# A change to a kernel

A Trainium2 kernel in raw Bass. Each change is traced through the code before it is run; then its result is given, and at the end why.

## The inputs

From the reference program:

~~~python
D_MODEL = 2048
BATCH = 1
SEQ = 512
DEPTH = 1
CHUNK = 64
SB_BLOCK = 128
N_MEM = 256
D_MIX = D_MODEL
N_GROUPS = 4
GROUP_WIDTH = D_MIX // N_GROUPS
N_GROUP_HEADS = 4
HEAD_DIM = GROUP_WIDTH // N_GROUP_HEADS
GLA_DK = HEAD_DIM // 2
GLA_LOWRANK = 16
GLA_NORMALIZER = 16.0
DN_CONV = 4
ROPE_THETA = 10000.0
N_CROSS_HEADS = 4
CROSS_HEAD_DIM = D_MODEL // N_CROSS_HEADS
D_FF = 4 * D_MODEL
NORM_EPS = 1e-6
RET_COLS = (GROUP_WIDTH, GROUP_WIDTH, GROUP_WIDTH, GROUP_WIDTH)
GLA_COLS = (N_GROUP_HEADS * GLA_DK, N_GROUP_HEADS * GLA_DK, GROUP_WIDTH, GROUP_WIDTH, GLA_LOWRANK)
SB_COLS = (GROUP_WIDTH, GROUP_WIDTH, GROUP_WIDTH)
DN_COLS = (3 * GROUP_WIDTH, GROUP_WIDTH, N_GROUP_HEADS, N_GROUP_HEADS)
IN_SPLITS = RET_COLS + GLA_COLS + SB_COLS + DN_COLS
D_IN = sum(IN_SPLITS)
kernel_name = "hybrid_parallel_group_streaming_encoder"
_drawn_inputs = setup_inputs
def setup_inputs(seed: int = 0) -> dict:
    key = jax.random.key(seed)
    ks = jax.random.split(key, 21)
    f32 = jnp.float32
    nrm = lambda k, shape, scale: jax.random.normal(k, shape, f32) * scale
    gain = lambda k, shape: 1.0 + 0.02 * jax.random.normal(k, shape, f32)
    offset = jax.random.randint(ks[2], (BATCH, 1), 0, 4096, dtype=jnp.int32)
    positions = offset + jnp.arange(SEQ, dtype=jnp.int32)[None, :]
    dt0 = jnp.exp(jax.random.uniform(ks[9], (DEPTH, N_GROUP_HEADS), f32,
                                     minval=math.log(1e-3), maxval=math.log(1e-1)))
    return {
        "x": jax.random.normal(ks[0], (BATCH, SEQ, D_MODEL), f32),
        "mem": jax.random.normal(ks[1], (BATCH, N_MEM, D_MODEL), f32),
        "positions": positions,
        "ln_mix": gain(ks[3], (DEPTH, D_MODEL)),
        "w_in": nrm(ks[4], (DEPTH, D_MODEL, D_IN), D_MODEL ** -0.5),
        "gla_w_up": nrm(ks[5], (DEPTH, GLA_LOWRANK, N_GROUP_HEADS * GLA_DK), GLA_LOWRANK ** -0.5),
        "gla_b_up": nrm(ks[6], (DEPTH, N_GROUP_HEADS * GLA_DK), 0.02),
        "dn_conv_w": nrm(ks[7], (DEPTH, DN_CONV, 3 * GROUP_WIDTH), DN_CONV ** -0.5),
        "dn_a_log": jnp.log(jax.random.uniform(ks[8], (DEPTH, N_GROUP_HEADS), f32, minval=1.0, maxval=16.0)),
        "dn_dt_bias": dt0 + jnp.log(-jnp.expm1(-dt0)),
        "mix_head_norm": gain(ks[10], (DEPTH, D_MIX)),
        "w_mix_out": nrm(ks[11], (DEPTH, D_MIX, D_MODEL), D_MIX ** -0.5),
        "ln_cross": gain(ks[12], (DEPTH, D_MODEL)),
        "ln_mem": gain(ks[13], (DEPTH, D_MODEL)),
        "w_cross_q": nrm(ks[14], (DEPTH, D_MODEL, D_MODEL), D_MODEL ** -0.5),
        "w_cross_kv": nrm(ks[15], (DEPTH, D_MODEL, 2 * D_MODEL), D_MODEL ** -0.5),
        "w_cross_o": nrm(ks[16], (DEPTH, D_MODEL, D_MODEL), D_MODEL ** -0.5),
        "ln_mlp": gain(ks[17], (DEPTH, D_MODEL)),
        "w_mlp_up": nrm(ks[18], (DEPTH, D_MODEL, D_FF), D_MODEL ** -0.5),
        "w_mlp_down": nrm(ks[19], (DEPTH, D_FF, D_MODEL), D_FF ** -0.5),
        "ln_final": gain(ks[20], (D_MODEL,)),
    }
def setup_inputs(seed=0):
    import zlib
    import numpy as np
    out = dict(_drawn_inputs(seed))
    spreads = {}
    factors = {'ln_mix': 2.877,
     'gla_b_up': 8.0,
     'mix_head_norm': 4.556,
     'ln_cross': 8.0,
     'ln_mem': 8.0,
     'ln_mlp': 10.645,
     'ln_final': 8.301}
    for name, (base, spread) in spreads.items():
        noise = np.random.default_rng([zlib.crc32(name.encode()), seed]).standard_normal(out[name].shape)
        drawn = base * np.exp(spread * noise) if base else spread * noise
        out[name] = __import__('jax').numpy.asarray(drawn.astype(out[name].dtype))
    for name, factor in factors.items():
        out[name] = (out[name] * factor).astype(out[name].dtype)
    return out
~~~

## The kernel

This version passes the check below. Parts that the changes do not touch are left out, as marked.

~~~python
import math
from contextlib import ExitStack
import concourse.bass as bass
from concourse import mybir
F32 = mybir.dt.float32
F32R = mybir.dt.float32r
I32 = mybir.dt.int32
ALU = mybir.AluOpType
ACT = mybir.ActivationFunctionType
AX = mybir.AxisListType
P = 128
EPS = 1e-6
# ... lines 13 to 20 left out
    def at(self, d=0):
        return self.outer + (self.n + d)
# ... lines 23 to 33 left out
class Chain:
    def __init__(self, eng, sem):
        self.eng, self.sem, self.count = eng, sem, Count()
    def put(self, ins):
        ins.then_inc(self.sem, 1)
        self.count.step()
    def sync(self):
        self.eng.wait_ge(self.sem, self.count.at())
    def link(self, ins):
        self.put(ins)
        self.sync()
# ... lines 45 to 62 left out
def build(nc, x_cols, mem_cols, positions, w_in, gla_w_up, dn_a_log, dn_dt_bias,
          w_mix_out, w_cross_q, w_cross_kv, w_cross_o, w_small, vec_cols, conv_cols,
          w_mlp_up, w_mlp_down, ln_final, inv_freq, out, park="Internal"):
    D, S = x_cols.shape
# ... lines 67 to 70 left out
    NH = GW // P
    RANK = gla_w_up.shape[1]
    DK = P // 2
    CONV = (conv_cols.shape[1] - 2) // (3 * NH)
    CH = 64
# ... lines 76 to 102 left out
    BETA, DECAY = 32, 64
# ... lines 104 to 115 left out
    with ExitStack() as ctx:
        def alloc(scope):
            return lambda name, shape, dt=F32: scope.enter_context(nc.sbuf_tensor(name, shape, dt))
        on = {name: ctx.enter_context(nc.semaphore(name)) for name in SEMS}
# ... lines 120 to 130 left out
        M = [ctx.enter_context(nc.psum_tensor(f"mix_ps{j}", [P, S], F32)) for j in range(6)]
# ... lines 132 to 140 left out
        sb = alloc(ctx)
# ... lines 142 to 145 left out
        with ExitStack() as scope:
            sb = alloc(scope)
            stage = sb("stage", [P, 2, 6, S])
            rows = sb("rows", [P, S])
# ... lines 150 to 159 left out
        sb = alloc(ctx)
# ... lines 161 to 164 left out
        sb = alloc(ctx)
# ... lines 166 to 178 left out
        sb = alloc(ctx)
# ... lines 180 to 182 left out
        ident = sb("ident", [P, P])
        ones = sb("ones", [P, P])
# ... lines 185 to 190 left out
        rcols = sb("rcols", [P, NT, 2 * NH])
        mix = ctx.enter_context(ExitStack())
        sb = alloc(mix)
# ... lines 194 to 199 stand in the diff
            osq = sb("osq", [P, 4, S])
            sb("mixers_below", [P, 20 * S])
            oacc = sb("oacc", [P, S])
        sb = alloc(mix)
        sq = sb("sq", [P, S])
        nrm = sb("nrm", [P, S])
# ... lines 206 to 211 stand in the diff
            dist = sb("dist", [P, S])
            pos_row = sb("pos_row", [1, S], I32)
            pos_rowf = sb("pos_rowf", [1, S])
            freq_col = sb("freq_col", [P, 1])
            ang = sb("ang", [P, S])
            ret_q = sb("ret_q", [P, S])
            ret_k = sb("ret_k", [P, S])
            ret_t = sb("ret_t", [P, 2, S])
# ... lines 220 to 226 stand in the diff
            dn_dt = sb("dn_dt", [P, S])
            dn_bs = sb("dn_bs", [P, S])
            dn_lt = sb("dn_lt", [P, S])
# ... lines 230 to 279 left out
        sb = alloc(ctx)
# ... lines 281 to 469 left out
        def _(pool):
            chain = Chain(pool, on["pool_chain"])
            pool.dma_start(convs[:], conv_cols).then_inc(on["vec_in"], 16)
            chain.put(nc.gpsimd.memset(ident[:], 0.0))
            chain.put(nc.gpsimd.memset(ones[:], 1.0))
            chain.put(nc.gpsimd.memset(eps_col[:], EPS))
            chain.sync()
            nc.gpsimd.affine_select(out=ident[:], in_=ident[:], compare_op=ALU.not_equal, fill=1.0, base=0,
                                    pattern=[[-1, P]], channel_multiplier=1).then_inc(on["consts"], 1)
            pool.dma_start(cols[DECAY:DECAY + NH, 20:21], dn_a_log.rearrange("a h -> h a")).then_inc(
                on["small_in"], 16)
            pool.dma_start(cols[DECAY:DECAY + NH, 21:22], dn_dt_bias.rearrange("a h -> h a")).then_inc(
                on["small_in"], 16)
            pool.dma_start(gla_up[:], gla_w_up[0]).then_inc(on["up_in"], 16)
            for slot in range(2):
                pool.dma_start(cols[DECAY:DECAY + NH, 24 + slot:25 + slot], dn_a_log.rearrange("a h -> h a")).then_inc(
                    y_parked[slot], 16)
            def triangle(t, sign, base, op):
                chain.link(nc.gpsimd.memset(t, 1.0))
# ... lines 489 to 494 stand in the diff
                nb = P // (2 * h)
                chain.link(nc.gpsimd.memset(lvl_mask[:, n], 0.0))
                upper = lvl_mask[:, n].rearrange("p (b two h) -> p b two h", two=2, h=h)[:, :, 1, :]
                chain.link(nc.gpsimd.memset(upper, 1.0))
                chain.link(nc.gpsimd.affine_select(out=upper, in_=upper, compare_op=ALU.is_ge, fill=0.0, base=0,
                                                   pattern=[[-2 * h, nb], [0, h]], channel_multiplier=1))
                chain.put(nc.gpsimd.affine_select(out=upper, in_=upper, compare_op=ALU.is_ge, fill=0.0, base=h - 1,
# ... lines 502 to 507 stand in the diff
                                      allow_small_or_imprecise_dtypes=True))
            nc.gpsimd.memset(pos_rowf[:], 0.0).then_inc(on["dist_ready"], 1)
            slabs, heads = Count(5), Count()
            def park_y(tile):
                pool.wait_ge(on["heads_done"], heads.at(2))
                slot = heads.first % 2
                pool.dma_start(y_park[bass.ds(tile, 1), :, :].rearrange("a p s -> p a s"),
# ... lines 515 to 519 left out
            with pool.Fori(0, NH // 2) as i:
                slabs.enter(i, 8)
                heads.enter(i, 2)
                for par in range(2):
                    make_gate(stage[:, par, 3])
# ... lines 525 to 558 left out
            def park_kv(ready, base, tiles, dst, i, slot):
                pool.wait_ge(on[ready], i * 2 + (base + slot + 1))
# ... lines 561 to 565 left out
            for hd in range(NH):
# ... lines 567 to 569 left out
                for j in range(NT):
                    d = packed(sb_x, j)[:, 0:P]
                    last = nc.gpsimd.affine_select(out=d, in_=d, compare_op=ALU.is_gt, fill=FAR, base=0,
                                                   pattern=[[1, P]], channel_multiplier=-1)
# ... lines 574 to 581 left out
            def load_y(at, n):
                pool.dma_start(main[:, bass.ds(at, n)], y_park[bass.ds(at, n)].rearrange("k p s -> p k s")).then_inc(
# ... lines 584 to 604 left out
            def sum_squares(park=False, squared=xsq):
                for k in range(KT):
                    if park:
                        pool.wait_ge(on["slab_out"], OUT0 + k + 1)
# ... lines 609 to 612 left out
                    else:
                        pool.wait_ge(on["xacc_ready"], squares.at())
                        ins = nc.gpsimd.tensor_tensor(xacc[:], xacc[:], squared[:, k % 2], ALU.add)
# ... lines 616 to 627 left out
            def sum_hidden(p, buf):
# ... lines 629 to 633 left out
                nc.gpsimd.tensor_tensor(s4, a12, s2, ALU.subtract).then_inc(on["u_summed"], 1)
# ... lines 635 to 661 left out
            pool.wait_ge(on["slab_out"], first_cols)
# ... lines 663 to 670 left out
        def _(pe):
            slabs, act, act_out, heads, levels = Count(), Count(), Count(), Count(), Count()
            mm = nc.tensor.matmul
# ... lines 674 to 677 left out
            def window(mixer=None, n=S, new_act=False, new_mem=False, last_use=False, rows=P):
                slot = slabs.first % 2
                pe.wait_ge(on["slab_lo"], slabs.at(1))
                if slabs.first >= 2:
                    pe.wait_ge(on["slab_out"], slabs.at(-1))
# ... lines 683 to 711 left out
            def norm_sum():
                pe.wait_ge(on["sq_ready"], heads.at(1))
                mm(M[1][:], ones[:], sq[:], start=True, stop=True).then_inc(on["norm_sum"], 1)
# ... lines 715 to 718 left out
            def attend(weights):
                pe.wait_ge(on["vtok_ready"], heads.at(1))
                for j in range(NT):
                    last = mm(M[0][:, j * P:S], vtok[:, j], packed(weights, j), start=j == 0, stop=j == NT - 1)
                last.then_inc(on["o_ready"], 1)
            pe.wait_ge(on["consts"], 1)
            def opening_total():
# ... lines 726 to 728 left out
                mm(M[0][:], ones[:], oacc[:], start=True, stop=True).then_inc(on["opening_pe"], 1)
                yield SEG
            def tables():
                pe.wait_ge(on["opening_dve"], 1)
                pe.wait_ge(on["opening_act"], 1)
                mm(M[0][:], ones[0:1, :], pos_rowf[:], start=True, stop=True).then_inc(on["opening_pe"], 1)
# ... lines 735 to 737 left out
                for n, r in enumerate((BETA, DECAY)):
                    for t in range(NT):
                        last = nc.tensor.transpose(M[1 + n][:, t * NH:(t + 1) * NH], rows[r:r + NH, t * P:(t + 1) * P],
                                                   ident[r:r + NH, r:r + NH])
# ... lines 742 to 750 stand in the diff
                scores(ret_k, ret_q, "ret_scores")
                yield SEG
                pe.wait_ge(on["ret_w"], heads.at(1))
                attend(ret_wt)
                yield HOP
                yield HOP
                yield HOP
                norm_sum()
                heads.step()
                yield SEG
                yield SEG
            def delta_norms(hd):
                for n, t in enumerate((dn_gb, dn_dt)):
                    pe.wait_ge(on["dn_sq"], hd * 2 + (n + 1))
                    mm(M[n][:], ones[:], t[:], start=True, stop=True).then_inc(on["dn_l2"], 1)
# ... lines 766 to 770 left out
                yield SEG
            def delta(par, hd):
                q, k, v = (dn_c[:, t] for t in range(3))
# ... lines 774 to 782 stand in the diff
                yield HOP
                for c in range(NT):
                    mm(tile(M[2], c), tile(k, c), tile(k, c), start=True, stop=True)
                    last = mm(tile(M[3], c), tile(k, c), tile(q, c), start=True, stop=True)
# ... lines 787 to 796 left out
                for n in range(1, 7):
                    pe.wait_ge(on["dn_ct"], hd * 7 + (n + 1))
                    pe.wait_ge(on["dn_x"], hd * 7 + n)
                    for c in range(NT):
                        last = mm(halves_of(tile(M[2], c), n, 0), tile(dn_ctt[:, n % 2], c),
# ... lines 802 to 806 left out
                    for c in range(NT):
# ... lines 808 to 810 left out
                        rows = slice(0, P if n < 6 else P // 2)
# ... lines 812 to 833 left out
                pe.wait_ge(on["dn_inv"], hd * 2 + 4)
                for c in range(NT):
                    if c:
                        pe.wait_ge(on["dn_state"], hd * 3 + c)
                        mm(M[4][:, 0:P], tile(dn_wt, c), dn_st[:], start=True, stop=True).then_inc(on["dn_ws"], 1)
# ... lines 839 to 842 left out
                    if c < NT - 1:
                        mm(M[5][:, 0:P], tile(dn_kdec, c), v_new, start=True, stop=True).then_inc(on["dn_ds"], 1)
# ... lines 845 to 856 left out
            def gla_logits():
                pe.wait_ge(on["up_in"], 16)
                for p in range(2):
                    mm(M[p][:], gla_up[:, p * P:(p + 1) * P], rows[0:RANK, :], start=True, stop=True).then_inc(
                        on["gla_z"], 1)
            def gla(par):
                half = lambda t, hh: t[hh * DK:(hh + 1) * DK]
# ... lines 864 to 929 left out
            def stick(par):
                for hh in range(2):
# ... lines 932 to 934 left out
                    if hd == 2:
                        pe.wait_ge(on["mem_add"], KT)
                        mm(M[1][:, 0:NMEM], ones[:], macc[:], start=True, stop=True).then_inc(on["mem_total"], 1)
                    if hh == 0:
                        pe.wait_ge(on["slab_out"], slabs.at())
# ... lines 940 to 1008 left out
            def total(n):
# ... lines 1010 to 1012 left out
                mm(M[5][:], ones[:], xacc[:], start=True, stop=True).then_inc(on["x_total"], 1)
# ... lines 1014 to 1017 left out
            def keys_window(p, j, hh):
# ... lines 1019 to 1021 left out
                pe.wait_ge(on["slab_out"], slabs.at(-1))
# ... lines 1023 to 1029 left out
            def scores_block(p, j):
# ... lines 1031 to 1035 left out
                pe.wait_ge(on["slab_out"], CQ0 + 2 * NT * p + 2 * (j + 1))
# ... lines 1037 to 1073 left out
            def values_window(h, new_act=False, between=None):
                slot = slabs.first % 2
                pe.wait_ge(on["slab_lo"], slabs.at(1))
                pe.wait_ge(on["slab_out"], slabs.at(-1))
# ... lines 1078 to 1089 left out
            def out_window(j, b, first=False, last_use=False):
                if not first:
                    pe.wait_ge(on["out_added"], j * 4 + (b - 3))
                for i in range(MT * NH):
                    if b == 0:
                        pe.wait_ge(on["slab_out"], j * NH + (CO0 + i // MT + 1))
# ... lines 1096 to 1122 left out
            pe.wait_ge(on["slab_out"], slabs.at())
# ... lines 1124 to 1144 left out
            def product(c, n, q):
# ... lines 1146 to 1150 left out
                pe.wait_ge(on["slab_out"], c * 14 + (SLABS + i - free + 1))
# ... lines 1152 to 1154 left out
                for half in range(2):
                    h = 14 * n + 2 * q + half
                    pe.wait_ge(on["slab_lo"], c * 28 + (SLABS + h + 1))
                    wh, wl = half_w[0][h % 4], half_w[1][h % 4]
                    for t in range(2):
                        for j in range(2):
                            uh, ul = (u_slot[q][:, part, 2 * half + j, t * P:(t + 1) * P] for part in range(2))
                            first, last = half == 0 and j == 0, half == 1 and j == 1
                            mm(bank[:, t], uh, wh[:, j], start=first, stop=False)
                            mm(bank[:, t], ul, wh[:, j], start=False, stop=False)
                            ins = mm(bank[:, t], uh, wl[:, j], start=False, stop=last)
# ... lines 1166 to 1169 left out
                        product(c, n, q)
        @block.scalar
        def _(act):
# ... lines 1173 to 1179 stand in the diff
                act.wait_ge(raw_in[slot], slabs.at(1) * 8 + 8 * slot)
                if nxt >= 2:
                    act.wait_ge(on["slab_mul"], slabs.at())
                fn(w_hi[:, slot], w_raw[:, slot], ACT.Copy).then_inc(on["slab_hi"], 1)
# ... lines 1184 to 1187 left out
            def silu_part(t):
                chain.link(fn(t, t, ACT.Exp, scale=-1.0))
                chain.link(fn(t, t, ACT.Ln, bias=1.0))
                return fn(t, t, ACT.Exp, scale=-1.0)
            def rsqrt(dst, src, scale, eps=True, power=-0.5):
                chain.link(fn(dst, src, ACT.Ln, scale=scale, bias=eps_col[:]))
                return fn(dst, dst, ACT.Exp, scale=power)
            def head_starts():
                act.wait_ge(on["heads_done"], heads.at(1))
            def values(bank):
                act.wait_ge(on["vt_ready"], heads.at(1))
                fn(vtok[:].rearrange("p t s -> p (t s)"), bank[:], ACT.Copy).then_inc(on["vtok_ready"], 1)
# ... lines 1200 to 1214 left out
            fn(small(w_hi), small(w_raw), ACT.Copy).then_inc(on["slab_hi"], 1)
            for q in range(4):
                act.wait_ge(x_in[q], 16)
                for k in range(4 * q, 4 * q + 4):
                    fn(act_hi[:, k], x_t[:, k], ACT.Copy, scale=vecs[:, V_MIX + k:V_MIX + k + 1]).then_inc(on["xg_hi"], 1)
# ... lines 1220 to 1229 left out
            def tables():
# ... lines 1231 to 1238 left out
                chain.link(fn(sq[a], sq[a], ACT.Exp, scale=-1.0))
# ... lines 1240 to 1243 left out
                for h in range(NH):
                    last = fn(ret_dec[:, h], dist[:], ACT.Exp, scale=LOG_GAMMA[h])
                    if h < NH - 1:
                        chain.put(last)
# ... lines 1248 to 1250 left out
                chain.put(fn(sin_t[:], sin_t[:], ACT.Sin))
# ... lines 1252 to 1255 left out
                act.wait_ge(on["opening_pe"], 3)
                for n in range(2):
                    last = fn(rcols[:, :, n * NH:(n + 1) * NH], M[1 + n][:, 0:NT * NH].rearrange("p (t h) -> p t h", h=NH),
# ... lines 1259 to 1274 stand in the diff
                yield SEG
                norm()
                yield SEG
                yield SEG
# ... lines 1279 to 1281 left out
            def delta_squares(hd):
                for n, t in enumerate((dn_gb, dn_dt)):
                    act.wait_ge(on["dn_silu"], hd * 3 + (n + 1))
                    fn(t[:], dn_c[:, n], ACT.Square).then_inc(on["dn_sq"], 1)
            def delta_norms(hd):
                for n, t in enumerate((dn_gb, dn_dt)):
                    act.wait_ge(on["dn_l2"], hd * 2 + (n + 1))
                    rsqrt(t[:], M[n][:], 1.0).then_inc(on["dn_inv"], 1)
            def delta_first():
# ... lines 1291 to 1293 left out
                yield SEG
                delta_norms(0)
                delta_silu(0, 2, dn_temp[2])
                yield SEG
            def delta(hd):
                act.wait_ge(on["bcast_ps"], hd + 1)
                fn(dn_gb[:], M[0][:], ACT.Copy).then_inc(on["dn_gbev"], 1)
                act.wait_ge(on["dn_dd"], hd + 1)
                fn(dn_dt[:], dn_dt[:], ACT.Exp).then_inc(on["dn_dt"], 1)
                act.wait_ge(on["dn_cols"], hd + 1)
                chain.link(fn(dn_cols[:, 0:3].rearrange("p a t -> p (a t)"),
                              dn_cols[:, 4:7].rearrange("p a t -> p (a t)"), ACT.Exp))
                nc.scalar.copy(cols[:, 18:19], cols[:, 17:18]).then_inc(on["dn_colexp"], 1)
                fn(dn_gb[:], dn_gb[:], ACT.Exp).then_inc(on["dn_eg"], 1)
                def take_u(n):
# ... lines 1309 to 1311 left out
                    fn(halves_of(dn_uu[:], n, 0), halves_of(M[2][:], n, 0), ACT.Copy).then_inc(on["dn_uev"], 1)
# ... lines 1313 to 1327 left out
                fn(dn_wt[:], M[3][:], ACT.Copy).then_inc(on["dn_uwev"], 1)
# ... lines 1329 to 1340 left out
            def gla(par):
# ... lines 1342 to 1345 left out
                def decay(n):
                    act.wait_ge(on["gla_d"], par * 9 + n + 1)
                    fn(gla_e[:, n % 2], gla_e[:, n % 2], ACT.Exp, scale=1.0 / 16).then_inc(on["gla_e"], 1)
# ... lines 1349 to 1377 left out
            def stick(par):
                for hh in range(2):
# ... lines 1380 to 1397 left out
                    chain.link(fn(sb_l[:], sb_l[:], ACT.Exp, scale=-1.0))
# ... lines 1399 to 1410 left out
                window(mixer)
            with act.Fori(0, NH // 2) as i:
                slabs.enter(i, 8)
# ... lines 1414 to 1420 stand in the diff
            heads.leave(NH // 2)
            chain.count.leave(NH // 2)
            mixer = delta_first()
            for _ in range(2):
                window(mixer)
            with act.Fori(0, NH // 2) as i:
                slabs.enter(i, 8)
                heads.enter(i, 2)
                chain.count.enter(i, 2 * DN_LINKS)
# ... lines 1430 to 1460 left out
            for k in range(KT):
                wait_free(k)
                fn(act_hi[:, k, 0:NMEM], mem_back[:, k], ACT.Copy, scale=vecs[:, V_MEM + k:V_MEM + k + 1]).then_inc(
# ... lines 1464 to 1472 left out
            def activations(gain=None, free=wait_free):
                for k in range(KT):
                    free(k)
                    yield k
                    scale = {} if gain is None else {"scale": vecs[:, gain + k:gain + k + 1]}
                    fn(act_hi[:, k], main[:, k], ACT.Copy, **scale).then_inc(on["xg_hi"], 1)
# ... lines 1479 to 1485 left out
            def key_hi(p):
                act.wait_ge(kv_loaded[p], 16)
                fn(k_hi[p][:], k_raw[p][:], ACT.Copy).then_inc(on["key_hi"], 1)
# ... lines 1489 to 1502 left out
            def scores_hi(j, hh):
# ... lines 1504 to 1506 left out
                fn(product_part(vo_hi, j, hh), quads(down_ps[3 * (1 - slabs.first % 2)][:]), ACT.Copy).then_inc(
# ... lines 1508 to 1536 left out
            def value_hi(k):
                free_scored(k)
                fn(act_hi[:, k, 0:NMEM], v_raw[:, k], ACT.Copy).then_inc(on["xg_hi"], 1)
            def values_hi(h):
                slabs.step()
                act.wait_ge(on["slab_mul"], slabs.at())
                fn(vo_hi[:, MT * h:MT * (h + 1)], down_ps[3 * (1 - slabs.first % 2)][:], ACT.Copy).then_inc(on["vo_hi"], 1)
                split_hi()
            def turned_hi(i, src):
                fn(pt_part(act_hi, i), halves(src), ACT.Copy).then_inc(on["pt_hi"], 1)
# ... lines 1547 to 1575 left out
            def hidden_square(c, w):
                act.wait_ge(on["slab_out"], slabs.at())
# ... lines 1578 to 1582 left out
            def hidden_hi(c, j):
# ... lines 1584 to 1586 left out
                fn(u_hi[:], ucomb[:, j % 2, 1:], ACT.Copy).then_inc(on["u_hi_done"], 1)
            def up_chunk(c, first=False, last=False):
                for w in range(MC):
# ... lines 1590 to 1594 left out
                    if first and 2 <= w <= NT + 1:
                        for g in (0, 2):
                            act.wait_ge(on["main_turned"], 4 * (w - 2) + g + 1)
                            fn(main[:, 4 * g:4 * g + 4, (w - 2) * P:(w - 1) * P],
                               M[2 + g][:].rearrange("p (k d) -> p k d", d=P), ACT.Copy).then_inc(on["main_even"], 1)
# ... lines 1600 to 1609 left out
            def half_hi(c, h):
                n, q, half = h // 14, h % 14 // 2, h % 2
                whole = c * 2 + (n + 1)
                if q in SUM_AT:
                    act.wait_ge(on["half_sums"], c * 16 + (8 * n + SUM_AT[q] + half + 1))
# ... lines 1615 to 1619 left out
                fn(half_w[0][h % 4][:], source[q][:, 2 * half:2 * half + 2], ACT.Copy).then_inc(on["slab_hi"], 1)
# ... lines 1621 to 1644 left out
            def final_rstd(a, done):
# ... lines 1646 to 1650 left out
                fn(fcols[:, 4, a:a + 2], fcols[:, 4, a:a + 2], ACT.Exp, scale=-0.5).then_inc(on["fin_rstd"], 1)
# ... lines 1652 to 1660 left out
            act.wait_ge(on["slab_out"], done - PROD + 4)
# ... lines 1662 to 1669 left out
            act.wait_ge(on["slab_out"], done - PROD + 5)
# ... lines 1671 to 1677 left out
            act.wait_ge(on["slab_out"], done)
            squares_of(2, 0, left)
            final_rstd(0, 2)
        @block.vector
        def _(dve):
            chain = Chain(dve, on["dve_chain"])
# ... lines 1684 to 1690 stand in the diff
                dve.wait_ge(on["slab_hi"], slabs.at(2))
                tt(w_lo[:, slot], w_raw[:, slot], f32(w_hi[:, slot]), ALU.subtract).then_inc(on["slab_lo"], 1)
            def evict_scaled(dst):
                dve.wait_ge(on["slab_mul"], slabs.at())
                tt(dst, G[(slabs.first - 1) % 2][:], rstd[:], ALU.mult).then_inc(on["slab_out"], 1)
            def window(mixer, dst):
                evict_scaled(dst)
                if mixer is not None:
                    dve.wait_ge(on["slab_out"], slabs.at())
# ... lines 1700 to 1704 left out
            def y_out(tile, slot, hg, gated=True):
                gain = vecs[:, bass.ds(tile + V_HEAD, 1)]
                dve.wait_ge(on["norm_ready"], hg + 1)
                dve.wait_ge(y_parked[slot], hg * 8 + (16 - 8 * slot))
                if gated:
                    chain.link(stt(out=nrm[:], in0=M[0][:], scalar=gain, in1=nrm[:], op0=ALU.mult, op1=ALU.mult))
# ... lines 1711 to 1715 left out
            def clamp_gate(g):
                ts(gtmp[:], g, GATE_FLOOR, None, ALU.max).then_inc(on["gate_clamped"], 1)
# ... lines 1718 to 1728 left out
            tt(small(w_lo), small(w_raw), f32(small(w_hi)), ALU.subtract).then_inc(on["slab_lo"], 1)
            dve.wait_ge(on["special_in"], 32)
            for k in range(KT):
                dve.wait_ge(on["xg_hi"], k + 1)
                stt(out=act_lo[:, k], in0=x_t[:, k], scalar=vecs[:, V_MIX + k:V_MIX + k + 1], in1=f32(act_hi[:, k]),
                    op0=ALU.mult, op1=ALU.subtract).then_inc(on["act_ready"], 1)
# ... lines 1735 to 1744 left out
            def tables():
# ... lines 1746 to 1758 left out
                ts(cos_t[:], cos_t[:], -1.0, math.pi / 2, ALU.mult, ALU.add).then_inc(on["opening_dve"], 1)
# ... lines 1760 to 1766 left out
                chain.put(v.memset(nrm[a, 0::P], 0.0))
                chain.link(stt(out=gtmp[a], in0=gtmp[a], scalar=0.0, in1=sq[a], op0=ALU.max, op1=ALU.add))
                chain.link(ts(gtmp[a], gtmp[a], cols[a, 22:23], -1.0, ALU.mult, ALU.mult))
                v.tensor_tensor_scan(rows[a], nrm[a], gtmp[a], 0.0, ALU.mult, ALU.add).then_inc(on["opening_dve"], 1)
                dve.wait_ge(on["opening_act"], 3)
                chain.link(ts(ret_dec[:], ret_dec[:], P ** -0.5, None, ALU.mult))
                chain.link(v.memset(ret_dec[CH:P, :, 0:CH], 0.0))
# ... lines 1774 to 1779 left out
            def retention(par, hd):
                q, k = stage[:, par, 0], stage[:, par, 1]
                yield HOP
                clamp_gate(stage[:, par, 3])
                dve.wait_ge(on["ret_rot"], hd + 1)
# ... lines 1785 to 1791 stand in the diff
                yield HOP
                dve.wait_ge(on["ret_scores"], hd + 1)
                for j in range(NT):
                    last = tt(packed(ret_wt, j), score_ps(j),
                              ret_dec[:, bass.ds(hd, 1), 0:WID[j]].rearrange("p a s -> p (a s)"), ALU.mult)
                last.then_inc(on["ret_w"], 1)
                yield SEG
                yield HOP
                y_out(hd + Y_RET, par, hd + H_RET)
                yield SEG
                yield HOP
                yield SEG
            def delta_conv(par, hd, t):
                for i in range(CONV - 1, -1, -1):
                    d = CONV - 1 - i
                    w = convs[:, bass.ds(hd + (i * 3 * NH + t * NH), 1)]
                    if d == 0:
                        chain.link(ts(dn_c[:, t], stage[:, par, t], w, None, ALU.mult))
                    else:
                        chain.link(stt(out=dn_c[:, t, d:S], in0=stage[:, par, t, 0:S - d], scalar=w,
                                       in1=dn_c[:, t, d:S], op0=ALU.mult, op1=ALU.add))
                ts(dn_temp[t][:], dn_c[:, t], GATE_FLOOR, None, ALU.max).then_inc(on["dn_clamped"], 1)
# ... lines 1814 to 1817 left out
            def delta_scaled(hd):
                dve.wait_ge(on["dn_silu"], hd * 3 + 3)
                dve.wait_ge(on["dn_inv"], hd * 2 + 1)
# ... lines 1821 to 1828 stand in the diff
                yield SEG
                yield HOP
                delta_conv(0, 0, 2)
                delta_silu(0, (2,))
                delta_scaled(0)
                yield SEG
            def delta(par, hd):
                gcol = rcols[:, :, bass.ds(hd + NH, 1)]
# ... lines 1837 to 1846 stand in the diff
                chain.put(tt(flat3(dn_bs[:]), flat3(M[1][:]), every_tile(tri_strict[:]), ALU.mult))
                dve.wait_ge(on["dn_gbev"], hd + 1)
                chain.link(tt(flat3(dn_dt[:]), flat3(dn_gb[:]), wide(gcol), ALU.subtract))
                ts(dn_dt[:], dn_dt[:], 0.0, None, ALU.min).then_inc(on["dn_dd"], 1)
                g_last = dn_gb[:, P - 1::P].unsqueeze(2)
                v.tensor_copy(col(4), gcol)
                tt(col(5), g_last, gcol, ALU.subtract)
# ... lines 1854 to 1867 left out
                chain.put(tt(flat3(dn_xx[:]), every_tile(ident[:]), flat3(M[4][:]), ALU.subtract))
                ins = tt(flat3(dn_xt[:]), every_tile(ident[:]), flat3(dn_ctt[:, 0]), ALU.subtract)
# ... lines 1870 to 1872 left out
                def take_v(n):
                    dve.wait_ge(on["dn_x"], hd * 7 + n)
                    dve.wait_ge(on["dn_v"], hd * 6 + n)
                    if n < 6:
                        xx = halves_of(dn_xx[:], n, 0)
                        chain.put(tt(xx, xx, halves_of(M[3][:], n, 0), ALU.subtract))
                    rows = slice(0, P if n < 6 else P // 2)
                    xt = halves_of(dn_xt[:], n, 1)[rows]
                    tt(xt, xt, halves_of(M[4][:], n, 1)[rows], ALU.subtract).then_inc(on["dn_x"], 1)
# ... lines 1882 to 1887 stand in the diff
                    take_v(t + 2)
                    delta_conv(1 - par, hd + 1, t)
                yield SEG
# ... lines 1891 to 1896 left out
                clamp_gate(stage[:, par, 3])
                yield SEG
                yield HOP
                for c in range(NT):
                    if c:
                        dve.wait_ge(on["dn_ws"], hd * 3 + c)
                        tt(dn_vn[:], dn_uu[:, c * P:(c + 1) * P], M[4][:, 0:P], ALU.subtract).then_inc(on["dn_vnew"], 1)
# ... lines 1904 to 1927 left out
            def gla(par):
# ... lines 1929 to 1932 left out
                def distances(n):
# ... lines 1934 to 1938 left out
                    tt(e_lo, mid, lo, ALU.subtract).then_inc(on["gla_d"], 1)
# ... lines 1940 to 1995 left out
            def stick(par):
                for hh in range(2):
# ... lines 1998 to 2008 left out
                    tt(sb_m[:], sb_m[:], sb_l[:], ALU.subtract).then_inc(on["sb_lk"], 1)
# ... lines 2010 to 2022 left out
            tt(rows[0:SMALL], G[0][0:SMALL], rstd[0:SMALL], ALU.mult).then_inc(on["slab_out"], 1)
            dve.wait_ge(on["slab_out"], slabs.at())
# ... lines 2025 to 2075 left out
            for k in range(KT):
                dve.wait_ge(on["mem_hi"], k + 1)
                stt(out=act_lo[:, k, 0:NMEM], in0=mem_back[:, k], scalar=vecs[:, V_MEM + k:V_MEM + k + 1],
                    in1=f32(act_hi[:, k, 0:NMEM]), op0=ALU.mult, op1=ALU.subtract).then_inc(
                    on["mem_split"], 1)
            def kv_out(slot):
                dve.wait_ge(on["slab_mul"], slabs.at())
                tt(kv_t[:, slot], G[(slabs.first - 1) % 2][:, 0:NMEM], mem_r[:], ALU.mult).then_inc(on["slab_out"], 1)
# ... lines 2084 to 2109 left out
            def split_activations(gain=None, take_last=None, landed=None, next_slab=True, take_at=KT - 1):
                for k in range(KT):
                    if take_last is not None and k == take_at:
                        take_last()
                    if take_last is not None and k == KT - 1:
                        if landed is None:
                            dve.wait_ge(on["slab_out"], slabs.at())
# ... lines 2117 to 2129 left out
            def add_to_main(m):
                dve.wait_ge(on["slab_mul"], slabs.at())
                tt(main[:, m], main[:, m], G[(slabs.first - 1) % 2][:], ALU.add).then_inc(on["slab_out"], 1)
            def residual(fill):
                for m in range(KT - 1):
                    if m % 4 == 0:
                        dve.wait_ge(main_back[m // 4], 16 * fill)
# ... lines 2137 to 2141 left out
            def key_lo(p):
                dve.wait_ge(on["key_hi"], p + 1)
                tt(k_lo[:], k_raw[p][:], f32(k_hi[p][:]), ALU.subtract).then_inc(on["key_lo"], 1)
            def scores_lo(n, j, hh):
# ... lines 2146 to 2148 left out
                tt(product_part(vo_lo, j, hh), quads(down_ps[3 * (1 - slabs.first % 2)][:]),
                   f32(product_part(vo_hi, j, hh)), ALU.subtract).then_inc(on["slab_out"], 1)
# ... lines 2151 to 2189 left out
            def value_lo(k):
                splits.step()
                dve.wait_ge(on["xg_hi"], KT + splits.n)
                tt(act_lo[:, k, 0:NMEM], v_raw[:, k], f32(act_hi[:, k, 0:NMEM]), ALU.subtract).then_inc(on["act_ready"], 1)
            def values_lo(n):
# ... lines 2195 to 2199 left out
                tt(vo_lo[:, pair], down_ps[3 * (1 - slabs.first % 2)][:], f32(vo_hi[:, pair]), ALU.subtract).then_inc(
                    on["slab_out"], 1)
                split_lo()
            def turned_lo(i, src):
                dve.wait_ge(on["pt_hi"], i + 1)
                tt(pt_part(act_lo, i), halves(src), f32(pt_part(act_hi, i)), ALU.subtract).then_inc(on["pt_ready"], 1)
# ... lines 2206 to 2228 left out
            def hidden_relu(c, w):
# ... lines 2230 to 2232 left out
                stt(out=urelu[w % 2][:], in0=G[(slabs.first - 1) % 2][:], scalar=0.0, in1=rstd[:], op0=ALU.max,
                    op1=ALU.mult).then_inc(on["slab_out"], 1)
            def hidden_lo(c, j):
# ... lines 2236 to 2238 left out
                tt(u_lo[:], ucomb[:, j % 2, 1:], f32(u_hi[:]), ALU.subtract).then_inc(on["u_lo_done"], 1)
# ... lines 2240 to 2266 left out
            def half_lo(c, h):
                q, half = h % 14 // 2, h % 2
                dve.wait_ge(on["slab_hi"], c * 28 + (SLABS + h + 1))
                tt(half_w[1][h % 4][:], source[q][:, 2 * half:2 * half + 2], f32(half_w[0][h % 4][:]),
                   ALU.subtract).then_inc(on["slab_lo"], 1)
            def first_sum(c, n, half):
# ... lines 2273 to 2275 left out
                if past_first(c, n > 0):
                    dve.wait_ge(on["slab_lo"], c * 28 + (14 * n + SLABS - 14 + 3 + half))
                    dve.wait_ge(on["half_sums"], c * 16 + (8 * n - 8 + 4))
                tt(t1[:, cut], b12[:, cut], b11[:, cut], ALU.subtract).then_inc(on["half_sums"], 1)
            def second_sum(c, n, half):
# ... lines 2281 to 2283 left out
                dve.wait_ge(on["slab_lo"], c * 28 + (14 * n + SLABS - 14 + 13 + half))
                tt(t24[:, cut], b22[:, cut], t1[:, cut], ALU.subtract).then_inc(on["half_sums"], 1)
            def third_sum(c, n, half):
                cut = slice(2 * half, 2 * half + 2)
                dve.wait_ge(on["slab_lo"], c * 28 + (14 * n + SLABS - 14 + 11 + half))
                tt(t3[:, cut], b22[:, cut], b12[:, cut], ALU.subtract).then_inc(on["half_sums"], 1)
            def fourth_sum(c, n, half):
# ... lines 2291 to 2293 left out
                dve.wait_ge(on["slab_lo"], c * 28 + (14 * n + SLABS + 5 + half))
                tt(t24[:, cut], b21[:, cut], t24[:, cut], ALU.subtract).then_inc(on["half_sums"], 1)
            def read(c, q, last=False):
# ... lines 2297 to 2299 left out
                dve.wait_ge(on["slab_out"], c * 14 + (SLABS + q))
# ... lines 2301 to 2305 left out
                tt(acc[n][q_], acc[n][q_], blocks(bank), ALU.add).then_inc(on["slab_out"], 1)
            def beside_product(c, q, last=False, sums=True):
                if last and q == 12:
                    dve.wait_ge(on["slab_out"], done - PROD + 4)
# ... lines 2310 to 2335 left out
            def last_sums(i):
                dve.wait_ge(on["slab_out"], done - PROD + i)
# ... lines 2338 to 2412 left out
~~~

## The check

Each version is built for the chip and then run in the instruction-level simulator with its race detector on. The run must end, and the outputs must be finite and agree with the reference within bounds. A version can fail by a data race, a semaphore race, a deadlock, NaN or inf, wrong values, a read of memory that it has not written, or a refusal by the build. The simulator fills memory that was never written with NaN and refuses most reads of bytes that still belong to an earlier tile.

## Change 1, to the kernel above

~~~diff
--- before.py
+++ after.py
@@ -194,6 +194,7 @@
         tri_suffix = sb("tri_suffix", [P, P])
         tri_incl = sb("tri_incl", [P, P])
         tri_strict = sb("tri_strict", [P, P])
+        ones_round = sb("ones_round", [P, P], F32R)
         lvl_mask = sb("lvl_mask", [P, 7, P])
         with ExitStack() as scope:
             sb = alloc(scope)
@@ -206,6 +207,7 @@
         ytile = sb("ytile", [P, 2, S])
         with ExitStack() as scope:
             sb = alloc(scope)
+            rot = sb("rot", [P, P])
             cos_t = sb("cos_t", [P, S])
             sin_t = sb("sin_t", [P, S])
             ret_dec = sb("ret_dec", [P, NH, S])
@@ -220,7 +222,7 @@
             ret_wt = sb("ret_wt", [P, PK])
         with ExitStack() as scope:
             sb = alloc(scope)
-            dn_rows = sb("dn_rows", [P, S])
+            dn_rows = sb("dn_rows", [P, S], F32R)
             dn_gb = sb("dn_gb", [P, S])
             dn_c = sb("dn_c", [P, 3, S])
             dn_s = sb("dn_s", [P, 3, S])
@@ -489,6 +491,7 @@
                 chain.put(nc.gpsimd.affine_select(out=t, in_=t, compare_op=op, fill=0.0, base=base,
                                                   pattern=[[-sign, P]], channel_multiplier=sign))
             triangle(tri_suffix[:], 1, 0, ALU.is_ge)
+            chain.put(nc.gpsimd.memset(ones_round[:].bitcast(F32), 1.0))
             triangle(tri_incl[:], -1, 0, ALU.is_ge)
             triangle(tri_strict[:], -1, 0, ALU.is_gt)
             for n, h in enumerate(LEVELS):
@@ -502,6 +505,11 @@
                                                   pattern=[[2 * h, nb], [0, h]], channel_multiplier=-1))
             chain.sync()
             nc.gpsimd.memset(cols[0:1, 31:32], 0.0).then_inc(on["consts"], 1)
+            chain.link(nc.gpsimd.memset(rot[:], 0.0))
+            for m0, base, fill in ((0, -CH, -1.0), (CH, 0, 1.0)):
+                half = rot[:, m0:m0 + CH]
+                chain.put(nc.gpsimd.affine_select(out=half, in_=half, compare_op=ALU.not_equal, fill=fill, base=base,
+                                                  pattern=[[-1, CH]], channel_multiplier=1))
             pool.dma_start(pos_row[:], positions).then_inc(on["pos_in"], 16)
             pool.dma_start(freq_col[:], inv_freq).then_inc(on["pos_in"], 16)
             chain.link(nc.gpsimd.iota(dist[:], pattern=[[1, S]], base=0, channel_multiplier=-1,
@@ -742,9 +750,11 @@
                 last.then_inc(on["opening_pe"], 1)
                 yield SEG
             def retention(par):
-                v = stage[:, par, 2]
+                q, k, v = (stage[:, par, t] for t in range(3))
                 head_starts()
                 pe.wait_ge(on["slab_out"], slabs.at())
+                mm(M[0][:], rot[:], q, start=True, stop=True)
+                mm(M[1][:], rot[:], k, start=True, stop=True).then_inc(on["ret_rot"], 1)
                 turn(M[2], lambda t: v[:, t * P:(t + 1) * P], "vt_ready")
                 yield SEG
                 pe.wait_ge(on["ret_qk"], heads.at(1))
@@ -774,9 +784,9 @@
                 tile = lambda t, c: t[:, c * P:(c + 1) * P]
                 head_starts()
                 pe.wait_ge(on["bcast_rows"], hd + 1)
-                mm(M[0][:], ones[DECAY:DECAY + NH, :], dn_rows[DECAY:DECAY + NH, :], start=True, stop=True)
-                mm(M[1][:], ones[BETA:BETA + NH, :], dn_rows[BETA:BETA + NH, :], start=True, stop=True).then_inc(
-                    on["bcast_ps"], 1)
+                for n, half in enumerate((slice(P // 2, P), slice(0, P // 2))):
+                    last = mm(M[n][:], ones_round[half, :], dn_rows[half, :], start=True, stop=True)
+                last.then_inc(on["bcast_ps"], 1)
                 yield HOP
                 pe.wait_ge(on["dn_qk"], hd + 1)
                 turn(M[4], lambda t: tile(v, t), "vt_ready")
@@ -1173,7 +1183,7 @@
             chain = Chain(act, on["act_chain"])
             slabs, heads = Count(), Count()
             fn = nc.scalar.activation
-            RET_LINKS, DN_LINKS = 6, 13
+            RET_LINKS, DN_LINKS = 3, 13
             def split_hi():
                 nxt = slabs.first + 1
                 slot = nxt % 2
@@ -1259,16 +1269,8 @@
                               ACT.Copy)
                 last.then_inc(on["opening_act"], 1)
                 yield SEG
-            def retention(par):
+            def retention():
                 head_starts()
-                act.wait_ge(on["slab_out"], slabs.at(-1))
-                for n in range(2):
-                    chain.put(fn(ret_t[0:CH, n], stage[CH:P, par, n], ACT.Copy, scale=-1.0))
-                    last = fn(ret_t[CH:P, n], stage[0:CH, par, n], ACT.Copy)
-                    if n == 0:
-                        chain.put(last)
-                chain.sync()
-                last.then_inc(on["ret_rot"], 1)
                 values(M[2])
                 gate_sigmoid(heads.at())
                 yield SEG
@@ -1414,7 +1416,7 @@
                 heads.enter(i, 2)
                 chain.count.enter(i, 2 * RET_LINKS)
                 for par in range(2):
-                    mixer = retention(par)
+                    mixer = retention()
                     for _ in range(4):
                         window(mixer)
             slabs.leave(NH // 2)
@@ -1684,7 +1686,7 @@
             slabs, heads, parked = Count(), Count(), Count()
             v = nc.vector
             tt, ts, stt = v.tensor_tensor, v.tensor_scalar, v.scalar_tensor_tensor
-            RET_LINKS, DN_LINKS = 6, 23
+            RET_LINKS, DN_LINKS = 6, 25
             f32 = lambda t: t.bitcast(F32)
             def split_lo():
                 slot = (slabs.first + 1) % 2
@@ -1785,7 +1787,7 @@
                 for n, t in enumerate((q, k)):
                     dst = (ret_q, ret_k)[n]
                     chain.put(tt(dst[:], t, cos_t[:], ALU.mult))
-                    chain.link(tt(ret_t[:, n], ret_t[:, n], sin_t[:], ALU.mult))
+                    chain.link(tt(ret_t[:, n], M[n][:], sin_t[:], ALU.mult))
                 chain.put(tt(ret_q[:], ret_q[:], ret_t[:, 0], ALU.add))
                 tt(ret_k[:], ret_k[:], ret_t[:, 1], ALU.add).then_inc(on["ret_qk"], 1)
                 yield SEG
@@ -1821,8 +1823,19 @@
                 stt(out=dn_c[:, 0], in0=dn_c[:, 0], scalar=QSCALE, in1=dn_gb[:], op0=ALU.mult, op1=ALU.mult)
                 dve.wait_ge(on["dn_inv"], hd * 2 + 2)
                 tt(dn_c[:, 1], dn_c[:, 1], dn_dt[:], ALU.mult).then_inc(on["dn_qk"], 1)
+            def delta_rows(hd):
+                of_head = lambda r: ident[r:r + NH, bass.ds(hd + r, 1)]
+                for r in (DECAY, BETA):
+                    chain.put(ts(dn_rows[r:r + NH], rows[r:r + NH], of_head(r), None, ALU.mult))
+                chain.sync()
+                for r, rest in ((DECAY, 3 * P // 4), (BETA, 0)):
+                    last = stt(out=dn_rows[rest:rest + NH], in0=rows[r:r + NH], scalar=of_head(r),
+                               in1=f32(dn_rows[r:r + NH]), op0=ALU.mult, op1=ALU.subtract)
+                last.then_inc(on["bcast_rows"], 1)
             def delta_first():
                 yield HOP
+                chain.link(v.memset(dn_rows[:].bitcast(F32), 0.0))
+                delta_rows(0)
                 for t in range(2):
                     delta_conv(0, 0, t)
                 delta_silu(0, (0, 1))
@@ -1837,10 +1850,6 @@
                 beta = rcols[:, :, bass.ds(hd, 1)]
                 col = lambda n: dn_cols[:, n].unsqueeze(2)
                 wide = lambda c: c.broadcast_to([P, NT, P])
-                ts(dn_rows[DECAY:DECAY + NH], rows[DECAY:DECAY + NH],
-                   ident[DECAY:DECAY + NH, bass.ds(hd + DECAY, 1)], None, ALU.mult)
-                ts(dn_rows[BETA:BETA + NH], rows[BETA:BETA + NH], ident[BETA:BETA + NH, bass.ds(hd + BETA, 1)], None,
-                   ALU.mult).then_inc(on["bcast_rows"], 1)
                 yield HOP
                 dve.wait_ge(on["dn_qk"], hd + 1)
                 dve.wait_ge(on["bcast_ps"], hd + 1)
@@ -1882,6 +1891,7 @@
                 yield SEG
                 take_v(1)
                 yield HOP
+                delta_rows(hd + 1)
                 dve.wait_ge(on["dn_at"], hd + 1)
                 dve.wait_ge(on["dn_qg"], hd + 1)
                 for t in range(2):
~~~

### Trace

1. Hunks in order.
- Allocation: `ones_round` (F32R, [P,P]) joins `mix`; `rot` ([P,P]) heads the retention scope; `dn_rows` becomes F32R.
- Pool: a memset of `ones_round` through an F32 view; a memset and two `affine_select` for `rot`.
- PE retention: two matmuls with `rot` into M[0] and M[1], and `ret_rot` now comes from PE.
- PE delta: two 64-row broadcasts of `dn_rows` into M[0] and M[1].
- Act: the half-swap copies and their `slab_out` wait go; RET_LINKS 6 to 3.
- DVE: `ret_t` is made from `M[n]`; `delta_rows` is added and called in `delta_first` and in mid-head for `hd + 1`; the writes at the head's start go; DN_LINKS 23 to 25.

2. `rot` values. For `m0=0, base=-CH` the expression is p - m - 64, zero at p = m+64, fill -1, so out[m] = -q[m+64]. For `m0=CH, base=0` it is zero at p = m', fill +1, so out[64+m'] = q[m']. That equals the removed copies, sign included.

3. Is `rot` complete before PE reads it? The memset is linked, and the two selects are put on the chain. The later `chain.link(nc.gpsimd.iota(dist[:]...` waits for the whole count, and only afterwards does `memset(pos_rowf...)` increment `dist_ready`. PE's `tables` reads `pos_rowf` behind the opening counts, before any retention head. `ones_round` is put before `chain.sync()`, ahead of `rot` and of the same `dist_ready` increment. Both are covered.

4. Placement. `osq` takes 4S, the same as `sq`, `nrm` and `ytile`. `mixers_below` reserves 20S. The retention scope is .25S + 2S + 4S + dist, two position rows, ang, q, k (6S) + 2S + 2.5S, about 16.75S, so `oacc` is not reached. Outside that scope the growth is 512 bytes per partition; the total cannot be formed from the print.

5. Retention on PE and DVE. q and k are slabs 0 and 1. PE's `wait_ge(on["slab_out"], slabs.at())` covers v, evicted after both. `ret_rot` rises once per head on the second matmul; the Trainium skill's TensorE page states that matmuls complete in program order, so it covers M[0] too. DVE waits `hd + 1`, multiplies, and `ret_qk` gates `scores`; `attend` and `norm_sum` write M[0] and M[1] later. `tt` has one PSUM input, which is legal.

Before the writes, `head_starts()` follows the previous head's `y_out`, judged by Act's `heads.at(1)` and Pool's `heads.at(2)`. Closed as far as the printed counts reach.

6. Link counts. Act removed three puts (two at n=0, one at n=1): 6 - 3 = 3. DVE's `delta_rows` has two puts per head: 23 + 2 = 25. The memset link and the first `delta_rows` fall before the loop, where the count simply carries.

7. `delta_rows` values. hi goes to rows 64..67 and 32..35; lo to 96..99 and 0..3. PE's first slice 64..127 sums 64..67 and 96..99 into M[0]; the second, 0..63, sums 32..35 and 0..3 into M[1]. The rest is zero from the linked memset. `chain.sync()` stands between hi and its reader. At hd=3 the call uses columns 68 and 36, inside `ident`, and gives zeros. The stt's inputs share a quadrant; its output starts in another, which the VectorE page describes as a held start, not an error.

8. Reuse of `dn_rows`. The write for head hd+1 follows DVE's `wait_ge(on["bcast_ps"], hd + 1)`, so PE has finished reading. In `delta_first` the bytes were `rot` and part of `cos_t`: DVE waited on `ret_rot` and itself read `cos_t`. Closed.

9. What else did the old `bcast_rows` order? Formerly it was incremented at the start of DVE's `delta`, after `delta_scaled(hd)`, which waits `dn_inv >= hd*2 + 2`. Act increments `dn_inv` on `rsqrt(t[:], M[n][:], 1.0)`; the read of M[n] is the linked Ln in front. So the old increment told PE that Act had finished with M[0] and M[1] of `delta_norms(hd)`.

Now for hd=0 the increment comes in `delta_first`'s first segment, before `delta_conv`, hence before `dn_sq` and `dn_l2`.

10. Does another line hold PE for hd=0? PE's printed sequence is `delta_norms` (M[0] and M[1], `dn_l2`), `yield SEG`, then `head_starts()`, `bcast_rows >= 1`, and the matmuls into M[0] and M[1]. By Act's and Pool's expressions the fifth head needs heads_done 5, reached with the last retention head's output, which precedes these norms. PE's `dn_qk` wait, which would cover Act's reads, comes after the broadcast and a HOP.

11. Can the slab traffic order it? PE's window for slab s waits `slab_lo` at s+1 and `slab_out` at s-1. Slab_out s-1 is the eviction opening DVE's window s-1, before that window's mixer segment with `delta_scaled(0)`. Slab_lo s+1 comes from `split_lo` in that window; the body of `window` is left out. Each DVE segment yields HOP ahead of its work, which fits a split there.

If DVE splits at HOP, it needs Act's `slab_hi` first. Act's `delta_silu(0, 2, ...)` in the same segment presumably needs DVE's `dn_clamped` from conv 2, after HOP. Act's split must then precede that part of its segment, and most naturally `delta_norms(0)` too. On that reading nothing orders Act's Ln on M[0] and M[1] with PE's new writes.

12. Later heads. The call `delta_rows(hd + 1)` stands in the middle of head hd, again before the next `delta_scaled`; whether heads_done follows Act's norm reads there lies in omitted lines. Head 0 is enough for the question.

13. Remaining doubt: `ones_round` and `dn_rows` receive bytes through F32 views before F32R matmuls; 1.0 and 0.0 are representable, and the Trainium skill does not say whether the producer's dtype is checked.

14. Weighing. Rotation, split, counts and `dn_rows` reuse close. The early `bcast_rows` loses the order between Act's `rsqrt` reads and PE's broadcast writes in M[0] and M[1]; the PSUM page makes an unguarded shared bank a collision. The forecast is a data race there, with reserve for the omitted window bodies.

Verdict before the run: it fails with a data race (chance of passing: 35 in 100).

### Result

The version failed with a data race.

~~~text
PsumBankConflict: PSUM bank conflict (core 0): PE WRITE(mix_ps0) and the earlier Activation READ(mix_ps0) both use PSUM bank 2, partitions 0-31, and nothing orders them: the earlier instruction is Activation instruction #111 and engine PE is only synchronized with Activation instructions through #110.
Prior Instruction I-9213 : ACT Activation wait:S[dn_l2]>=1 out=[dt.float32@dn_gb_set:[[512, 128], [1, 512]]] in=[dt.float32@mix_ps0_set:[[512, 128], [1, 512]], dt.float32@eps_col_set:[[1, 128], [1, 1]], 1, 0] func=ActivationFunctionType.Ln  update:S[act_chain]++1
Current Instruction I-2437 :  PE Matmult wait:S[bcast_rows]>=R[PE_tmp_2434] out=[dt.float32@mix_ps0_set:[[512, 128], [1, 512]]] in=[dt.float32r@dn_rows_set+32768:[[512, 64], [1, 512]], dt.float32r@ones_round_set+8192:[[128, 64], [1, 128]]] start_tensor_calc=True stop_tensor_calc=True tile_size=(64, 128) tile_position=(64, 0) 
~~~

## Trying a fix

Steps 9 to 11 found it. I-9213 is Act's Ln on mix_ps0, instruction #111; the failing write, I-2437, waits `bcast_rows`, which no longer follows `delta_scaled(0)`, so PE knows Act only through #110. Moving PE's `dn_qk` wait before the broadcasts restores that order.

~~~diff
--- before.py
+++ after.py
@@ -785,9 +785,9 @@
                 head_starts()
                 pe.wait_ge(on["bcast_rows"], hd + 1)
+                pe.wait_ge(on["dn_qk"], hd + 1)
                 for n, half in enumerate((slice(P // 2, P), slice(0, P // 2))):
                     last = mm(M[n][:], ones_round[half, :], dn_rows[half, :], start=True, stop=True)
                 last.then_inc(on["bcast_ps"], 1)
                 yield HOP
-                pe.wait_ge(on["dn_qk"], hd + 1)
                 turn(M[4], lambda t: tile(v, t), "vt_ready")
                 yield HOP
~~~

`dn_qk` follows DVE's wait for both `dn_inv` counts, hence both Ln reads. It also follows DVE's read of `dn_gb`, which Act overwrites after `bcast_ps`; a `dn_inv` wait alone would leave that open. No count or space changes. The former `bcast_rows` came after the same increment, so a new deadlock is unlikely. A fault hidden behind head 0 is the remaining risk. Chance of passing: 86 in 100.

The patched version passed the check.

The run confirms that the moved `dn_qk` wait satisfies the check; the patched version was not run on a chip. It cures the bank fault and keeps early `delta_rows`, but holds PE's broadcasts through `delta_scaled`, more than the banks alone need. The forecast's "would leave that open" for `dn_gb` is only likely: no run tested that, and it rests on left-out lines.

## Why change 1 failed

The deciding rule comes from the message and the PSUM page: two engines using one bank and quadrant need an order. Before the change `bcast_rows` stood behind `delta_scaled`'s `dve.wait_ge(on["dn_inv"], hd * 2 + 2)`, so it carried that order to PE.

A chip could be harmed too: the PSUM page gives `PSUM_COLLISION` and wrong read data if the accesses overlap, and an early matmul would also replace the norm sums.

The trace in hindsight. Steps 9 and 10 decided it: the old increment carried `dn_inv`, the new one does not, and `heads_done` and the later `dn_qk` wait do not replace it. Step 11 rested on the omitted `window` body ("presumably", "most naturally"); the message settles its doubt for head 0. Its "Each DVE segment yields HOP ahead of its work" is too wide: in DVE's `delta`, `take_v(1)` stands between a `yield SEG` and the `yield HOP`.

Recounted: Act links 6 - 3 = 3, DVE links 23 + 2 = 25, rows 64..67, 96..99, 32..35 and 0..3, and columns 68 and 36.

Step 4 used an unprinted PK. Step 7 gave the wrong ground for a held start: the rule compares an instruction's start quadrants with those of earlier instructions, not its output with its own inputs. Step 12 left later heads open, but for the norm reads a printed line closes them: PE's `pe.wait_ge(on["dn_inv"], hd * 2 + 4)` in head hd covers both of the next head. Step 9 asked what else the order protected but missed DVE's read of `dn_gb`, which Act overwrites after `bcast_ps`; the patched version orders that as well.

To carry over. When a semaphore increment moves earlier, list every access on all engines that its old position ordered before a conflicting one, through each wait in front of it, PSUM bank reads and reused SBUF buffers alike, and find what orders each now.
